# A change to a kernel

A Trainium2 kernel in raw Bass. Each change is traced through the code before it is run; then its result is given, and at the end why.

## The inputs

From the reference program:

~~~python
D_MODEL = 1024
BATCH = 1
SEQ = 512
DEPTH = 1
DEC_BATCH = 8
DEC_SEQ = 4
PAST_LEN = 4096
PAGE_SIZE = 128
ML_HEADS = 4
ML_DQK = 128
ML_DV = 256
ML_CHUNK = 128
GM_GROUPS = 4
GM_DG = 256
GM_CHUNK = 128
MOE_GROUPS = 4
MOE_PER_GROUP = 8
MOE_EXPERTS = MOE_GROUPS * MOE_PER_GROUP
MOE_TOPK = 2
MOE_HIDDEN = 256
EPS = 1e-6
SPLITS = (ML_HEADS * ML_DQK, ML_HEADS * ML_DQK, ML_HEADS * ML_DV, ML_HEADS * ML_DV, ML_HEADS, ML_HEADS, GM_GROUPS * GM_DG, GM_GROUPS * GM_DG, D_MODEL, D_MODEL)
IN_WIDTH = 2 * ML_HEADS * ML_DQK + 2 * ML_HEADS * ML_DV + 2 * ML_HEADS + 2 * GM_GROUPS * GM_DG + 2 * D_MODEL
kernel_name = 'hybrid_mlstm_gmlp_hmoe_step'
_drawn_inputs = setup_inputs
def setup_inputs(seed: int = 0) -> dict:
    key = jax.random.key(seed)
    ks = jax.random.split(key, 28)
    f32 = jnp.float32
    def nrm(k, shape, scale):
        return scale * jax.random.normal(k, shape, f32)
    mw = ML_HEADS * ML_DV
    gw = GM_GROUPS * GM_DG
    return {
        'x_prompt': nrm(ks[0], (BATCH, SEQ, D_MODEL), 1.0),
        'x_sample': nrm(ks[1], (DEC_BATCH, DEC_SEQ, D_MODEL), 1.0),
        'state_mlstm_C': nrm(ks[2], (DEPTH, DEC_BATCH, ML_HEADS, ML_DV, ML_DQK), 0.05),
        'state_mlstm_n': nrm(ks[3], (DEPTH, DEC_BATCH, ML_HEADS, ML_DQK), 0.5),
        'state_mlstm_m': nrm(ks[4], (DEPTH, DEC_BATCH, ML_HEADS), 1.0),
        'norm_mix_g': 1.0 + nrm(ks[5], (DEPTH, D_MODEL), 0.02),
        'w_in': nrm(ks[6], (DEPTH, D_MODEL, IN_WIDTH), D_MODEL ** -0.5),
        'ml_b_i': nrm(ks[7], (DEPTH, ML_HEADS), 0.5),
        'ml_b_f': 3.0 + nrm(ks[8], (DEPTH, ML_HEADS), 0.5),
        'ml_norm_g': 1.0 + nrm(ks[9], (DEPTH, ML_HEADS, ML_DV), 0.02),
        'gm_norm_g': 1.0 + nrm(ks[10], (DEPTH, GM_GROUPS, GM_DG), 0.02),
        'gm_ws': nrm(ks[11], (DEPTH, GM_GROUPS, GM_CHUNK, GM_CHUNK), 0.5 * GM_CHUNK ** -0.5),
        'gm_bs': 1.0 + nrm(ks[12], (DEPTH, GM_GROUPS, GM_CHUNK), 0.1),
        'p_a': nrm(ks[13], (DEPTH, mw, D_MODEL), mw ** -0.5),
        'p_b': nrm(ks[14], (DEPTH, gw, D_MODEL), gw ** -0.5),
        'w_out': nrm(ks[15], (DEPTH, D_MODEL, D_MODEL), D_MODEL ** -0.5),
        'norm_ffn_g': 1.0 + nrm(ks[16], (DEPTH, D_MODEL), 0.02),
        'rc_w': nrm(ks[17], (DEPTH, D_MODEL, MOE_GROUPS), D_MODEL ** -0.5),
        'rc_b': nrm(ks[18], (DEPTH, MOE_GROUPS), 0.01),
        'rf_w': nrm(ks[19], (DEPTH, MOE_GROUPS, D_MODEL, MOE_PER_GROUP), D_MODEL ** -0.5),
        'rf_b': nrm(ks[20], (DEPTH, MOE_GROUPS, MOE_PER_GROUP), 0.01),
        'e_wg': nrm(ks[21], (DEPTH, MOE_EXPERTS, D_MODEL, MOE_HIDDEN), D_MODEL ** -0.5),
        'e_wu': nrm(ks[22], (DEPTH, MOE_EXPERTS, D_MODEL, MOE_HIDDEN), D_MODEL ** -0.5),
        'e_wd': nrm(ks[23], (DEPTH, MOE_EXPERTS, MOE_HIDDEN, D_MODEL), MOE_HIDDEN ** -0.5),
        'final_norm_g': 1.0 + nrm(ks[24], (D_MODEL,), 0.02),
    }
def setup_inputs(seed=0):
    import zlib
    import numpy as np
    out = dict(_drawn_inputs(seed))
    spreads = {}
    factors = {'ml_norm_g': 9.662,
     'gm_norm_g': 8.609,
     'rc_b': 5.517,
     'rf_b': 4.31,
     'final_norm_g': 8.109,
     'norm_ffn_g': 2.756}
    for name, (base, spread) in spreads.items():
        noise = np.random.default_rng([zlib.crc32(name.encode()), seed]).standard_normal(out[name].shape)
        drawn = base * np.exp(spread * noise) if base else spread * noise
        out[name] = __import__('jax').numpy.asarray(drawn.astype(out[name].dtype))
    for name, factor in factors.items():
        out[name] = (out[name] * factor).astype(out[name].dtype)
    return out
~~~

## The kernel

This version passes the check below. Parts that the changes do not touch are left out, as marked.

~~~python
from contextlib import ExitStack
import numpy as np
import concourse.bass as bass
from concourse import mybir
ALU = mybir.AluOpType
ACT = mybir.ActivationFunctionType
F32 = mybir.dt.float32
F32R = mybir.dt.float32r
I32 = mybir.dt.int32
U32 = mybir.dt.uint32
AX = mybir.AxisListType.X
D = 1024
NP_TOK, NB, NL = 512, 8, 4
NS = NB * NL
T = NS + NP_TOK
HALF = T // 2
NCH = NP_TOK // 128
H, DQK, DV = 4, 128, 256
KC = D // 128
NE, NG, NPG, EH = 32, 4, 8, 256
EPS = 1e-6
CAP = 64
MAXK = T // CAP
NOV = (2 * T) // CAP
NBLK = NE + NOV
BIG = 1.0e30
COL = {"q": 0, "k": 512, "v": 1024, "og": 2048, "gates": 3072, "u": 3080, "gv": 4104, "ga": 5128, "gb": 6152}
NTILE = NCH + 1
UE = 2048
RING = 4
def tok_cols(t):
    return NS + 128 * t if t < NCH else 0
def rows(t):
    return 128 if t < NCH else NS
BLOCKS = ([("q", j) for j in range(4)] + [("k", j) for j in range(4)] + [("gates", 0)]
# ... lines 36 to 39 left out
NBK = len(BLOCKS)
AT = {b: i for i, b in enumerate(BLOCKS)}
BY_ACT = ("q", "k", "v", "gv", "u", "gb", "og", "ga", "gates")
WO0 = AT[("wo", 0)]
X_ORDER = (0, 1, KC, 2, 3, 4, 5, 6, 7)
SIDE = {i: [] for i in range(NBK)}
def _place_side_steps():
    def place(block, *steps):
        SIDE[block] += [step + (0,) * (3 - len(step)) for step in steps]
# ... lines 49 to 72 left out
STEPS = [s for i in range(NBK) for s in SIDE[i]]
SN = {s: n for n, s in enumerate(STEPS)}
def hands(step):
    kind, what, j = step
    if kind == "tr":
        return (1, 1) if what == "gv" and j % 2 else (0, 0)
    return {"rows": (2, 0), "mix": (0, 0), "s_pre": (2, 1), "s_c": (1, 0), "s_den": (1, 0), "s_ss": (0, 0),
            "ml1": (2, 1), "ml2": (1, 0), "ml3": (0, 0), "c_out": (0, 0)}[kind]
def evacs(kind, j):
    if kind == "pa" and j == 7:
        return 8, 10
    if kind == "wo":
        return 0, NTILE if j % 8 == 7 else 0
    return {"q": (1, 0), "k": (1, 0), "v": (1, 0), "gv": (1, 0), "gates": (1, 0), "u": (2, 2), "og": (2, 2),
            "gb": (1, 1), "ga": (1, 1), "pb": (0, 1), "pa": (0, 2)}[kind]
HA, HD, _a, _d = {}, {}, 0, 0
for _s in STEPS:
    HA[_s], HD[_s] = _a, _d
    _a, _d = _a + hands(_s)[0], _d + hands(_s)[1]
EA, ED, _a, _d = [], [], 0, 0
# ... lines 93 to 98 left out
ROOTS = [s for s in STEPS if s[0] in ("s_ss", "ml3")]
RN = {s: n for n, s in enumerate(ROOTS)}
def build(nc, x_prompt, x_sample, state_C, state_n, state_m, norm_mix_g, w_in, ml_b_i, ml_b_f, ml_norm_g,
# ... lines 102 to 105 left out
    def at(name, shape, dt, offset):
        return nc.alloc_sbuf_tensor_at(name, shape, dt, offset=offset)[:]
    def take(name, shape, dt=F32):
        place[name] = cur[0]
        cur[0] += (4 * int(np.prod(shape[1:])) + 31) // 32 * 32
        return at(name, shape, dt, place[name])
# ... lines 112 to 124 left out
    CT = take("CT", [128, H, DV])
# ... lines 126 to 143 left out
    E = take("E", [128, 8, 512])
# ... lines 145 to 158 left out
    xn_dram = nc.dram_tensor("xn_rows", (T, D), F32).ap()
    slot_dram = nc.dram_tensor("slot_rows", (NBLK * CAP, D), F32).ap()
# ... lines 161 to 163 left out
    def put(zone_name, name, shape, dt=F32):
        z = zone[zone_name]
        o = (z[0] + 31) // 32 * 32
        z[0] = o + 4 * int(np.prod(shape[1:]))
        assert z[0] <= z[1], (name, zone_name)
        return at(name, shape, dt, o)
    eraw = ([put("I", f"eraw{i}", [128, UE]) for i in range(3)] + [put("E", f"eraw{i}", [128, UE]) for i in range(3, 6)]
            + [put("A", "eraw6", [128, UE])] + [put("C", f"eraw{i}", [128, UE]) for i in range(7, 11)]
            + [put("B", "eraw11", [128, UE])])
# ... lines 173 to 194 left out
    GT = put("I", "GT", [128, 2, NTILE])
    triS = put("A", "triS", [128, 128])
    OH = put("B", "OH", [128, 2, NTILE, NE])
    RK = put("B", "RK", [128, NTILE + 1, NE])
    Lg = put("B", "Lg", [128, NTILE, NG + NE])
    W1 = put("B", "W1", [128, NTILE, NE])
    CW = put("B", "CW", [128, NCH, NE])
    OT = put("B", "OT", [128, 2, NTILE, NE])
# ... lines 203 to 206 left out
    VI = put("B", "VI", [CAP, NBLK])
    CO = put("B", "CO", [1, NOV, NE])
    ctx = ExitStack()
    with ctx:
        Z = ctx.enter_context(nc.psum_tensor("Z", [128, 2, 2, 512], F32))[:]
        M = ctx.enter_context(nc.psum_tensor("M", [128, 4, 512], F32))[:]
        def sem(name):
            return ctx.enter_context(nc.semaphore(name))
# ... lines 215 to 230 left out
        z_done = sem("z_done")
        ev_act = sem("ev_act")
        ev_dve = sem("ev_dve")
        side_mm = sem("side_mm")
        side_act = sem("side_act")
        side_dve = sem("side_dve")
        side_end = sem("side_end")
# ... lines 238 to 242 left out
        out_st = sem("out_st")
        root_in = sem("root_in")
# ... lines 245 to 265 left out
        ew_in = [sem(f"ew_in{i}") for i in range(3 * RING)]
# ... lines 267 to 285 left out
        N_MOE = 1 + NG + 3
        N_MISC = 8
        def cpiece(ap, i):
            h, vh, bh = i // 4, i // 2 % 2, i % 2
            return ap[0, 4 * bh:4 * bh + 4, h, 128 * vh:128 * vh + 128, :].rearrange("b v d -> v b d")
        CIN = [E[:, 3, :], E[:, 4, :], E[:, 6, :]]
        CTS = [E[:, 7, :], E[:, 2, :]]
        KWM = E[0:NS, 1, :]
        KWS = E[0:NS, 5, :]
        def bank(c):
            return Z[:, c // 2, c % 2, :] if c < 4 else M[:, c - 4, :]
        def zz(t):
            return Z[:, t % 2, :, 0:HALF]
        def two(ap):
            return ap.rearrange("p (a b) -> p a b", a=2)
        def weight_src(i):
            kind, j = BLOCKS[i]
            if kind == "wo":
                half, q = j // 8, j % 8
                return w_out[0, 128 * q:128 * q + 128, 512 * half:512 * half + 512]
            if kind in ("pa", "pb"):
                w = p_a if kind == "pa" else p_b
                return w[0].rearrange("(c p) n -> p c n", p=128)[:, :, 128 * j:128 * j + 128]
            c0 = COL[kind] + 128 * j
            return w_in[0].rearrange("(c p) n -> p c n", p=128)[:, :, c0:c0 + 128]
        def bank_up(k):
            return Z[:, k, 0, 0:4 * CAP]
        def bank_xt():
            return Z[:, 0, 1, :]
        def bank_out(k):
            return M[0:CAP, 2 * k:2 * k + 2, :]
        def each_block(eng, body):
            for b in (0, 1):
                body(b, b)
            with eng.Fori(1, NE // 2 - 1) as i:
                for k in range(2):
                    body(i * 2 + k, k)
            for b in (NE - 2, NE - 1):
                body(b, b % 2)
        def one(ap, e):
            return ap[e] if isinstance(e, int) else ap[bass.ds(e, 1)].rearrange("o a b -> (o a) b")
        def up_rows(w, e):
            return one(w[0], e).rearrange("(p c) n -> p (c n)", c=KC)
        def down_rows(w, e):
            return one(w[0], e).rearrange("(j p) n -> p j n", p=128)
        def slot_rows(b):
            return slot_dram[bass.ds(b * CAP, CAP), :]
        def wsize(i):
            return 512 if BLOCKS[i][0] == "wo" else KC * 128
        block = ctx.enter_context(nc.Block())
        @block.sync
        def _(sp):
            for t in range(NTILE):
                src = x_prompt[0, 128 * t:128 * t + 128, :] if t < NCH else x_sample.rearrange("b t d -> (b t) d")
                sp.dma_start(xtok[0:rows(t), t, :], src).then_inc(x_in[t], 16)
            for i in range(NBK):
                if i >= 3:
                    sp.wait_ge(w_lo, i - 2)
                n = wsize(i)
                dst = wraw[:, i % 3, 0:n]
                if n != 512:
                    dst = dst.rearrange("p (c n) -> p c n", c=KC)
                sp.dma_start(dst, weight_src(i)).then_inc(raw_in[i % 3], 16)
            sp.wait_ge(side_end, len(STEPS))
            sp.wait_ge(ev_dve, ED[AT[("og", 7)] + 1])
            def load_expert(b, k, part):
                src = (up_rows(e_wg, b), up_rows(e_wu, b), down_rows(e_wd, b))[part]
                dst = eraw[3 * k + part]
                if part == 2:
                    dst = dst.rearrange("p (j n) -> p j n", j=2)
                sp.dma_start(dst, src).then_inc(ew_in[3 * k + part], 16)
            for u in range(3 * RING):
                if u == 7:
                    sp.wait_ge(z_done, AT[("pa", 7)] + 1)
                if u == 11:
                    sp.wait_ge(z_done, NBK)
                load_expert(u // 3, u // 3, u % 3)
            with sp.Fori(1, NE // RING) as i:
                for k in range(RING):
                    b = i * RING + k
                    sp.wait_ge(up_done, b - (RING - 1))
                    load_expert(b, k, 0)
                    load_expert(b, k, 1)
                    sp.wait_ge(down_done, b - (RING - 1))
                    load_expert(b, k, 2)
            sp.wait_ge(routed, 1)
            sp.wait_ge(down_done, NE)
            n_ov = sp.value_load(ctl[0:1, NOV:NOV + 1], min_val=0, max_val=NOV)
            with sp.If(n_ov > 0):
                with sp.Fori(0, n_ov) as o:
                    e = sp.value_load(ctl[0:1, bass.ds(o, 1)], min_val=0, max_val=NE - 1)
                    sp.wait_ge(down_done, o + NE)
                    sp.dma_start(eraw[0], up_rows(e_wg, e)).then_inc(o_w, 16)
                    sp.dma_start(eraw[1], up_rows(e_wu, e)).then_inc(o_w, 16)
                    sp.dma_start(eraw[2].rearrange("p (j n) -> p j n", j=2), down_rows(e_wd, e)).then_inc(o_w, 16)
            for t in range(NTILE):
                sp.wait_ge(f_out, t + 1)
                dst = y_p[0, 128 * t:128 * t + 128, :] if t < NCH else y_s.rearrange("b t d -> (b t) d")
                sp.dma_start(dst, yg[0:rows(t), t, :]).then_inc(out_y, 16)
            sp.wait_ge(out_y, 16 * NTILE)
        @block.gpsimd
        def _(pool):
            n = [0]
            def step(ins):
                ins.then_inc(pool_step, 1)
                n[0] += 1
                pool.wait_ge(pool_step, n[0])
            pool.dma_start(gB, norm_mix_g[0:1, :].partition_broadcast(128)).then_inc(g_in, 16)
            step(nc.gpsimd.memset(ident, 0.0))
            step(nc.gpsimd.affine_select(out=ident, in_=ident, compare_op=ALU.not_equal, fill=1.0, base=0,
                                         pattern=[[-1, 128]], channel_multiplier=1))
            step(nc.gpsimd.memset(ones, 1.0))
            step(nc.gpsimd.affine_select(out=tri, in_=ones, compare_op=ALU.is_ge, fill=0.0, base=0,
                                         pattern=[[1, 128]], channel_multiplier=-1))
            step(nc.gpsimd.affine_select(out=selb, in_=ones[0:NS, 0:NB], compare_op=ALU.is_ge, fill=0.0, base=0,
                                         pattern=[[-NL, NB]], channel_multiplier=1))
# ... lines 402 to 428 left out
            def c_load(i):
                pool.dma_start(CIN[i % 3].rearrange("v (b d) -> v b d", b=4), cpiece(state_C, i)) \
                    .then_inc(c_in[i % 3], 16)
            def c_store(i):
                pool.dma_start(cpiece(C_s, i), CIN[i % 3].rearrange("v (b d) -> v b d", b=4)) \
                    .then_inc(c_st[i % 3], 16)
            def c_out_pieces():
                for h in range(H):
                    pool.dma_start(C_p[0, 0, h].rearrange("(v p) d -> p v d", p=128),
                                   E[:, h // 2, 256 * (h % 2):256 * (h % 2) + 256]
                                   .rearrange("p (v d) -> p v d", v=2)).then_inc(out_st, 16)
                pool.dma_start(n_p[0, 0], E[0:H, 2, 0:128]).then_inc(out_st, 16)
            for s in STEPS:
                over = SN[s] + 1
                kind, what, j = s
                if kind == "s_c":
                    k = what
                    pool.wait_ge(side_end, SN[s])
                    if k >= 2:
                        c_store(k - 2)
# ... lines 449 to 452 left out
                    if k == 16:
                        pool.wait_ge(side_end, over)
                        c_store(15)
                        for i in range(3):
                            pool.wait_ge(c_st[i], 16 * (6 if i == 0 else 5))
                        nc.gpsimd.memset(sm[0:1, 60:61], 0.0).then_inc(c_free, 1)
                elif kind == "tr" and what == "gv" and j == 7:
                    pool.wait_ge(side_end, over)
                    pool.dma_start(v_s[0].rearrange("b t g d -> (b t) (g d)"), xtok[0:NS, NCH, :]).then_inc(out_st, 16)
                elif kind == "rows":
                    pool.wait_ge(side_end, over)
                    pool.dma_start(m_s[0].rearrange("b h -> h b"), rws[:, 3, NL - 1:NS:NL],
                                   allow_slow_non_contiguous=True).then_inc(out_st, 16)
                    pool.dma_start(m_p.rearrange("o b h -> h (o b)"), rws[:, 3, T - 1:T]).then_inc(out_st, 16)
                elif kind == "s_pre":
                    pool.wait_ge(side_end, over)
                    c_load(0)
                elif kind == "s_den":
                    pool.wait_ge(side_end, over)
                    pool.dma_start(n_s[0].rearrange("b h d -> b (h d)"), n0s).then_inc(out_st, 16)
                elif kind == "c_out" and what == 1:
                    pool.wait_ge(side_end, over)
                    c_out_pieces()
            pool.dma_start(xres[:, 0:NCH, :], x_prompt[0].rearrange("(t p) d -> p t d", p=128)).then_inc(xr_in, 16)
            pool.dma_start(xres[0:NS, NCH, :], x_sample.rearrange("b t d -> (b t) d")).then_inc(xr_in, 16)
            pool.wait_ge(out_st, 16 * 9)
            pool.wait_ge(side_end, len(STEPS))
            nc.gpsimd.memset(nst, 1.0).then_inc(n_set, 1)
            pool.dma_start(rw[:, :, 0:NG], rc_w[0].rearrange("(c p) n -> p c n", p=128),
# ... lines 482 to 490 left out
            nc.gpsimd.iota(tok1, pattern=[[128, NTILE]], base=1, channel_multiplier=1,
                           allow_small_or_imprecise_dtypes=True)
            pool.wait_ge(z_done, AT[("pa", 7)] + 1)
            pool.wait_ge(ev_act, EA[WO0])
            pool.wait_ge(ev_dve, ED[WO0])
            pool.dma_start(gffn, norm_ffn_g.partition_broadcast(128)).then_inc(moe_consts, 16)
            nc.gpsimd.affine_select(out=triS, in_=ones, compare_op=ALU.is_gt, fill=0.0, base=0,
                                    pattern=[[1, 128]], channel_multiplier=-1).then_inc(moe_made, 1)
            pool.wait_ge(z_done, NBK)
            for k in range(2):
                nc.gpsimd.memset(xg[k], 0.0).then_inc(xg_made, 1)
# ... lines 502 to 505 left out
            for t in range(NTILE):
                pool.wait_ge(n_xn, t + 1)
                pool.dma_start(xn_dram[128 * t:128 * t + rows(t), :], xn[0:rows(t), t, :]).then_inc(xn_st, 16)
            pool.wait_ge(xn_st, 16 * NTILE)
            pool.wait_ge(zeroed, 16)
            pool.wait_ge(routed, 1)
            def gather(b, k):
                if not (isinstance(b, int) and b < 2):
                    pool.wait_ge(xt_done, b - 1)
                step_r(nc.gpsimd.tensor_copy(idx1[k], idx[:, bass.ds(b, 1)]), b + 1)
                nc.gpsimd.indirect_dma_start(xg[k], None, xn_dram, bass.IndirectOffsetOnAxis(idx1[k], 0),
                                             bounds_check=T - 1, oob_is_err=False).then_inc(rows_in[k], 16)
            def step_r(ins, count):
                ins.then_inc(idx_step, 1)
                pool.wait_ge(idx_step, count)
                nc.gpsimd.tensor_tensor(stat[0:1, 23:24], ones[0:1, 0:1], ones[0:1, 0:1], ALU.mult)
# ... lines 522 to 538 left out
        def transpose(out, in_, k):
            return nc.tensor.transpose(out, in_, ident[0:k, 0:k])
        @block.tensor
        def _(pe):
# ... lines 543 to 554 left out
            def position_weights(i):
                if i == 0:
                    pe.wait_ge(misc_in, 16 * N_MISC)
                    pe.wait_ge(x_lo, KC + 1)
                    for g in range(NG):
                        last = transpose(M[:, 3, 128 * g:128 * g + 128], wsraw[:, g, :], 128)
                    last.then_inc(ws_tr, 1)
                elif i == 1:
                    pe.wait_ge(ws_made, 1)
                    nc.tensor.matmul(M[0:NS, 0, 0:NG * NL], rep4, ws4, start=True, stop=True).then_inc(ws_tr, 1)
            def multiply(i):
                kind = BLOCKS[i][0]
                ah, al = (Hh, Hl) if kind in ("pa", "pb") else (Xh, Xl)
                if kind == "pb":
                    pe.wait_ge(ev_dve, ED[AT[("u", 7)] + 1])
                if kind == "pa":
                    pe.wait_ge(ev_dve, ED[AT[("og", 7)] + 1])
                hi = wh[:, i % 2, :].rearrange("p (c n) -> p c n", c=KC)
                lo = wl[:, i % 2, :].rearrange("p (c n) -> p c n", c=KC)
                steps = SIDE[i]
                at_piece = {KC * (m + 1) // (len(steps) + 1): st for m, st in enumerate(steps)}
                assert len(at_piece) == len(steps)
                for c in range(KC):
                    if i == 0:
                        pe.wait_ge(x_lo, max(3, c + 2))
                    if c in at_piece:
                        side(at_piece[c])
                    for f in range(2):
                        cols = slice(HALF * f, HALF * f + HALF)
                        z = zz(i)[:, f, :]
                        nc.tensor.matmul(z, hi[:, c, :], ah[:, c, cols], start=c == 0, stop=False)
                        nc.tensor.matmul(z, hi[:, c, :], al[:, c, cols], start=False, stop=False)
                    for f in range(2):
                        cols = slice(HALF * f, HALF * f + HALF)
                        last = nc.tensor.matmul(zz(i)[:, f, :], lo[:, c, :], ah[:, c, cols], start=False,
                                                stop=c == KC - 1)
                last.then_inc(z_done, 1)
            def multiply_out(i):
                half, q = BLOCKS[i][1] // 8, BLOCKS[i][1] % 8
                if half == 0:
                    pe.wait_ge(ev_dve, ED[WO0] - (3 if q < 7 else 0))
                for t in range(NTILE):
                    g = NTILE * half + t
                    out = bank((g + 2) % 8)
                    if q == 0 and g >= 8:
                        pe.wait_ge(ev_dve, ED[WO0 + 7] + 1 + g - 8)
                    cols = slice(tok_cols(t), tok_cols(t) + 128)
                    nc.tensor.matmul(out, Xh[:, q, cols], wh[:, i % 2, 0:512], start=q == 0, stop=False)
                    nc.tensor.matmul(out, Xl[:, q, cols], wh[:, i % 2, 0:512], start=False, stop=False)
                    last = nc.tensor.matmul(out, Xh[:, q, cols], wl[:, i % 2, 0:512], start=False, stop=q == 7)
                last.then_inc(z_done, 1)
            def rows_of(bank, lhs, rhs, n):
                for h in range(H):
                    nc.tensor.matmul(bank[:, n * h:n * h + n], lhs(h), rhs(h), start=True, stop=True)
            def side(step):
                kind, what, j = step
                n = SN[step]
                if n:
                    pe.wait_ge(side_end, n)
                if kind == "tr":
                    pe.wait_ge(ev_act, EA[AT[(what, j)]] + 1)
                    src = kT[:, j, :] if what == "k" else ev[:, AT[(what, j)] % 2, :]
                    for t in range(NCH):
                        transpose(M[:, 0, 128 * t:128 * t + 128], src[:, NS + 128 * t:NS + 128 * t + 128], 128)
                    last = transpose(M[0:NS, 1, 0:128], src[:, 0:NS], 128)
                elif kind == "rows":
                    pe.wait_ge(ev_act, EA[AT[("gates", 0)]] + 1)
                    for f in range(2):
                        last = nc.tensor.matmul(M[0:H, f, 0:HALF], ident[0:2 * H, H:2 * H],
                                                ev[0:2 * H, AT[("gates", 0)] % 2, HALF * f:HALF * f + HALF],
                                                start=True, stop=True)
                elif kind == "mix":
                    g = what // 2
                    for c in range(NCH):
                        nc.tensor.matmul(M[:, 0, 128 * c:128 * c + 128], xtok[:, c, 128 * what:128 * what + 128],
                                         wsT[:, g, :], start=True, stop=True)
                    last = nc.tensor.matmul(M[:, 1, 0:NS], xtok[0:NS, NCH, 128 * what:128 * what + 128],
                                            wsS[:, g, :], start=True, stop=True)
                elif kind == "s_pre":
                    rows_of(M[:, 0, :], lambda h: selh[:, h, :], lambda h: rws[:, 2, 0:NS], NS)
                    rows_of(M[:, 0, 4 * NS:], lambda h: selh[:, h, :], lambda h: m0s, NB)
                    rows_of(M[:, 1, :], lambda h: selh[:, h, :], lambda h: rws[:, 3, 0:NS], NS)
                    rows_of(M[0:NS, 2, :], lambda h: kT[:, h, 0:NS], lambda h: qT[:, h, 0:NS], NS)
                    transpose(M[0:NS, 3, 0:H], rws[:, 0, 0:NS], H)
                    transpose(M[0:NS, 3, H:2 * H], rws[:, 4, 0:NS], H)
                    transpose(M[0:NB, 3, 64:64 + H], rws[:, 4, NS:NS + NB], H)
                    for h in range(H):
                        last = transpose(M[:, 3, 16 + NB * h:16 + NB * h + NB], n0s[:, 128 * h:128 * h + 128], NB)
                elif kind == "s_c":
                    if what < 16:
                        pe.wait_ge(c_in[what % 3], 16 * (what // 3 + 1))
                        for b in range(4):
                            last = transpose(M[:, 0, 128 * b:128 * b + 128],
                                             CIN[what % 3][:, 128 * b:128 * b + 128], 128)
                    if what > 0:
                        i = what - 1
                        h, vh, bh = i // 4, i // 2 % 2, i % 2
# ... lines 652 to 655 left out
                        for b in range(4):
                            c0 = 16 * bh + NL * b
                            nc.tensor.matmul(num[:, c0:c0 + NL], CTS[i % 2][:, 128 * b:128 * b + 128],
                                             E[:, 0, 128 + NS * h + c0:128 + NS * h + c0 + NL], start=False,
                                             stop=bh == 1 and b == 3)
                        last = nc.tensor.matmul(M[:, 1, :], v, KWM, start=True, stop=True)
                elif kind == "s_den":
# ... lines 663 to 701 left out
            for i in range(NBK):
                if 2 <= i < WO0:
                    pe.wait_ge(ev_act, EA[i - 1])
                    pe.wait_ge(ev_dve, ED[i - 1])
                pe.wait_ge(w_lo, i + 1)
                if i >= WO0:
# ... lines 708 to 731 left out
            RB = M[:, 1, :]
# ... lines 733 to 747 left out
            last.then_inc(r_idx, 1)
            def tokens_by_feature(src):
                s = src.rearrange("q (p c) -> q p c", c=KC)
                for c in range(KC):
                    out = bank_xt()[:, CAP * c:CAP * c + CAP]
                    last = nc.tensor.matmul(out, s[:, :, c], ident[0:CAP, 0:CAP], start=True, stop=True) if c == 0 \
                        else transpose(out, s[:, :, c], CAP)
                return last
            def up(k, x, raws):
                for gu in range(2):
                    w = raws[gu].rearrange("p (c n) -> p c n", c=KC)
                    for j in range(2):
                        z = bank_up(k)[:, CAP * (2 * gu + j):CAP * (2 * gu + j) + CAP]
                        for c in range(KC):
                            last = nc.tensor.matmul(z, w[:, c, 128 * j:128 * j + 128], x[:, c, :], start=c == 0,
                                                    stop=c == KC - 1)
                return last
            def down(k, h, raw):
                for f in range(2):
                    for j in range(2):
                        last = nc.tensor.matmul(bank_out(k)[:, f, :], h[:, j, :],
                                                raw[:, D * j + 512 * f:D * j + 512 * f + 512], start=j == 0, stop=j == 1)
                return last
            def up_of(b, r, landed):
                pe.wait_ge(xt_ready, b + 1)
                pe.wait_ge(ew_in[3 * r], landed)
                pe.wait_ge(ew_in[3 * r + 1], landed)
                up(r % 2, xT[r % 2], eraw[3 * r:3 * r + 2]).then_inc(up_done, 1)
            def tokens_of(b, k, landed):
                pe.wait_ge(rows_in[k], landed)
                if not (isinstance(b, int) and b < 1):
                    pe.wait_ge(xt_ready, b)
                tokens_by_feature(xg[k]).then_inc(xt_done, 1)
            def down_of(b, r, landed):
                pe.wait_ge(h_ready, b + 1)
                pe.wait_ge(ew_in[3 * r + 2], landed)
                if not (isinstance(b, int) and b < 2):
                    pe.wait_ge(y_copied, b - 1)
                down(r % 2, hT[r % 2], eraw[3 * r + 2]).then_inc(down_done, 1)
            pe.wait_ge(routed, 1)
            tokens_of(0, 0, 16)
# ... lines 789 to 808 left out
            with pe.If(n_ov > 0):
                with pe.Fori(0, n_ov) as o:
# ... lines 811 to 813 left out
                    pe.wait_ge(o_w, o * 48 + 48)
                    up(0, xT[0], eraw[0:2]).then_inc(up_done, 1)
                    pe.wait_ge(h_ready, o + (NE + 1))
                    pe.wait_ge(y_copied, o + NE)
                    down(0, hT[0], eraw[2]).then_inc(down_done, 1)
        @block.scalar
        def _(act):
            n = [0]
            def step(ins):
                ins.then_inc(a_step, 1)
                n[0] += 1
                act.wait_ge(a_step, n[0])
            A = nc.scalar.activation
            def split(i):
                act.wait_ge(raw_in[i % 3], 16 * (i // 3 + 1))
                if i >= 2:
                    act.wait_ge(z_done, i - 1)
                m = wsize(i)
                A(wh[:, i % 2, 0:m], wraw[:, i % 3, 0:m], ACT.Copy).then_inc(w_hi, 1)
            def root(x, k):
                act.wait_ge(root_in, k + 1)
                step(A(x, x, ACT.Ln, bias=epsc[0:x.shape[0], :]))
                A(x, x, ACT.Exp, scale=-0.5).then_inc(root_out, 1)
# ... lines 837 to 849 left out
            def squares(half):
                act.wait_ge(n_set, 1)
                for t in range(NTILE):
                    r = rows(t)
                    act.wait_ge(ev_dve, ED[WO0 + 7 + 8 * half] + t + 1)
                    x = xres[0:r, t, 512 * half:512 * half + 512]
                    A(sq[0:r, :], x, ACT.Square, accum_out=nst[0:r, half, t:t + 1]).then_inc(n_ss, 1)
                    act.wait_ge(n_ss, NTILE * half + t + 1)
            def evacuate(i):
# ... lines 859 to 864 left out
                if kind == "pa" and j == 7:
                    for c in range(KC):
                        act.wait_ge(ev_dve, ED[i] if c < 7 else ED[i] + 9)
                        if c == 0:
                            act.wait_ge(z_done, AT[("ga", 7)] + 1)
                        A(Xh[:, c, :], sumT[:, c, :], ACT.Copy).then_inc(ev_act, 1)
                    return
                if kind in ("pa", "pb"):
                    return
                act.wait_ge(z_done, i + 1)
                if kind == "q":
                    A(two(qT[:, j, :]), zz(i), ACT.Copy, scale=float(DQK) ** -0.5).then_inc(ev_act, 1)
                elif kind == "k":
                    A(two(kT[:, j, :]), zz(i), ACT.Copy).then_inc(ev_act, 1)
                else:
                    if i >= 2:
                        act.wait_ge(ev_dve, ED[i] if BLOCKS[i - 1][0] in ("pa", "pb") else ED[i - 1])
                    if kind in ("v", "gv", "gates"):
                        before = BLOCKS[i - 2]
                        tr = ("rows", 0, 0) if before[0] == "gates" else ("tr",) + before
                        if tr in SN:
                            act.wait_ge(side_mm, SN[tr] + 1)
                        func = ACT.Gelu_apprx_tanh if kind == "gv" else ACT.Copy
                        r = 2 * H if kind == "gates" else 128
                        A(two(e[0:r]), zz(i)[0:r], func).then_inc(ev_act, 1)
                    elif kind == "u":
                        if j < 2:
                            act.wait_ge(side_mm, SN[("tr", "gv", 6 + j)] + 1)
                        A(two(e), zz(i), ACT.Gelu_apprx_tanh).then_inc(ev_act, 1)
                        act.wait_ge(ev_dve, ED[i] + 1)
                        A(Hh[:, j, :], e, ACT.Copy).then_inc(ev_act, 1)
                    elif kind in ("gb", "ga"):
                        A(two(e), zz(i), ACT.Tanh, scale=0.5).then_inc(ev_act, 1)
                    elif kind == "og":
                        A(two(e), zz(i), ACT.Tanh, scale=0.5).then_inc(ev_act, 1)
                        act.wait_ge(ev_dve, ED[i] + 1)
                        act.wait_ge(z_done, AT[("pb", 7)] + 1)
                        A(Hh[:, j, :], e, ACT.Copy).then_inc(ev_act, 1)
            def side(st):
                kind, what, j = st
                a, d = HA[st], HD[st]
                if hands(st)[0] == 0 and st not in RN:
                    return
                act.wait_ge(side_mm, SN[st] + 1)
                if kind == "tr":
                    act.wait_ge(side_dve, d + 1)
                    g = j // 2
                    for t in range(NTILE):
                        r = rows(t)
                        last = A(gjunk[0:r, :], xtok[0:r, t, 256 * g:256 * g + 256], ACT.Square,
                                 accum_out=gst[0:r, t:t + 1])
                        if t < NTILE - 1:
                            step(last)
                    last.then_inc(side_act, 1)
                elif kind == "s_ss":
                    root(E[:, 1, 0:128], RN[st])
                elif kind == "ml3":
                    root(E[:, 0, :], RN[st])
                elif kind == "rows":
                    step(A(two(rws[:, 1, :]), M[0:H, 0:2, 0:HALF], ACT.Identity, bias=gbias[:, 1:2]))
                    A(rws[:, 0, :], ev[0:H, AT[("gates", 0)] % 2, :], ACT.Identity, bias=gbias[:, 0:1]) \
                        .then_inc(side_act, 1)
                    step(A(rws[:, 4, :], rws[:, 1, :], ACT.Abs))
                    step(A(rws[:, 4, :], rws[:, 4, :], ACT.Exp, scale=-1.0))
                    A(rws[:, 4, :], rws[:, 4, :], ACT.Ln, bias=1.0).then_inc(side_act, 1)
                elif kind == "s_pre":
                    A(E[:, 0, 384:512], M[:, 1, 0:128], ACT.Exp, scale=-1.0)
                    act.wait_ge(side_dve, d + 1)
                    A(E[0:NS, 0, 0:128], E[0:NS, 0, 0:128], ACT.Exp, scale=-1.0)
                    A(E[:, 0, 128:256], E[:, 0, 128:256], ACT.Exp).then_inc(side_act, 1)
                    A(sm[0:NS, 4:8], sm[0:NS, 4:8], ACT.Exp)
                    A(sm[0:NB, 48:52], sm[0:NB, 48:52], ACT.Exp)
                    A(sm[:, 96:128], sm[:, 96:128], ACT.Exp).then_inc(side_act, 1)
                elif kind == "s_c":
                    if what < 16:
                        A(CTS[what % 2], M[:, 0, :], ACT.Copy).then_inc(side_act, 1)
                    else:
                        A(CTS[0][:, 0:1], sm[:, 0:1], ACT.Copy).then_inc(side_act, 1)
                elif kind == "s_den":
                    act.wait_ge(c_free, 1)
                    A(E[:, 6, 0:256], M[:, 2, 0:256], ACT.Copy)
                    A(E[:, 6, 256:512], M[:, 2, 0:256], ACT.Square).then_inc(side_act, 1)
                elif kind == "ml1":
                    A(E[:, 4, :], M[:, 1, :], ACT.Exp, scale=-1.0)
                    act.wait_ge(side_dve, d + 1)
                    A(E[:, 0, :], E[:, 0, :], ACT.Exp, scale=-1.0)
                    A(sm[:, 4:12], sm[:, 4:12], ACT.Exp).then_inc(side_act, 1)
                    for h in range(H):
                        last = A(E[:, 1, 128 * h:128 * h + 128], M[:, 0, 128 * h:128 * h + 128], ACT.Exp,
                                 scale=-1.0, bias=sm[:, 12 + h:13 + h])
                    last.then_inc(side_act, 1)
                elif kind == "ml2":
                    A(E[:, 2:4, :], M[:, 0:2, :], ACT.Copy)
                    A(E[:, 0:2, :], M[:, 0:2, :], ACT.Square).then_inc(side_act, 1)
            for i in range(NBK):
                if i + 1 < NBK:
                    split(i + 1)
                for s in SIDE[i]:
                    side(s)
                evacuate(i)
            squares(1)
            for t in range(NTILE):
                r = rows(t)
                act.wait_ge(n_tr, t + 1)
                if t >= 2:
                    act.wait_ge(n_log, t - 1)
                A(xnT[t % 2][:, :, 0:r], Z[:, t % 2, :, :].rearrange("p a (c n) -> p (a c) n", n=128)[:, :, 0:r],
                  ACT.Copy).then_inc(n_ev, 1)
            act.wait_ge(r_exp_in, 1)
            A(rt[:, 0:25], rt[:, 0:25], ACT.Exp).then_inc(r_exp_out, 1)
            def silu_of(b, k):
                act.wait_ge(up_done, b + 1)
                if not (isinstance(b, int) and b < 2):
                    act.wait_ge(h_ready, b - 1)
                A(sil[k], bank_up(k)[:, 0:2 * CAP], ACT.Silu).then_inc(sil_ready, 1)
            def out_of(b, k, stored=None):
                act.wait_ge(down_done, b + 1)
                if stored is not None:
                    act.wait_ge(y_st[k], stored)
                A(yout[k].rearrange("q (f n) -> q f n", f=2), bank_out(k), ACT.Copy).then_inc(y_copied, 1)
                act.wait_ge(y_copied, b + 1)
                act.dma_start(slot_rows(b), yout[k]).then_inc(y_st[k], 16)
            act.wait_ge(routed, 1)
# ... lines 988 to 1019 left out
        def _(dve):
            n = [0]
            V = nc.vector
            def step(ins):
                ins.then_inc(v_step, 1)
                n[0] += 1
                dve.wait_ge(v_step, n[0])
            def split(i):
                dve.wait_ge(w_hi, i + 1)
                m = wsize(i)
                V.tensor_tensor(wl[:, i % 2, 0:m], wraw[:, i % 3, 0:m], wh[:, i % 2, 0:m].bitcast(F32),
                                ALU.subtract).then_inc(w_lo, 1)
            def root_of(x, inv):
                y, u = newt[0:x.shape[0], 0, 0:x.shape[1]], newt[0:x.shape[0], 1, 0:x.shape[1]]
                step(V.tensor_scalar(x, x, inv, EPS, ALU.mult, ALU.add))
                step(V.tensor_scalar(y.bitcast(I32), x.bitcast(I32), -0.5, float(0x5f3759df), ALU.mult, ALU.add))
                for k in range(4):
                    step(V.tensor_tensor(u, y, y, ALU.mult))
                    step(V.scalar_tensor_tensor(u, u, -0.5, x, ALU.mult, ALU.mult))
                    out = x if k == 3 else y
                    step(V.scalar_tensor_tensor(out, u, 1.5, y, ALU.add, ALU.mult))
# ... lines 1041 to 1070 left out
            def hm(c, h, vh):
                if c == NCH:
                    return vtok[:, NCH, NS * (H * vh + h):NS * (H * vh + h) + NS]
                return vtok[:, c, 128 * (H * vh + h):128 * (H * vh + h) + 128]
            def evacuate(i):
                kind, j = BLOCKS[i]
                e = ev[:, i % 2, :]
                if kind == "u":
                    dve.wait_ge(ev_act, EA[i] + 1)
                    V.tensor_tensor(e, e, mixT[:, j, :], ALU.mult).then_inc(ev_dve, 1)
                    dve.wait_ge(ev_act, EA[i] + 2)
                    V.tensor_tensor(Hl[:, j, :], e, Hh[:, j, :].bitcast(F32), ALU.subtract).then_inc(ev_dve, 1)
                elif kind in ("gb", "ga"):
                    dve.wait_ge(ev_act, EA[i] + 1)
                    V.tensor_scalar(e, e, 0.5, 0.5, ALU.mult, ALU.add).then_inc(ev_dve, 1)
                elif kind == "pb":
                    dve.wait_ge(z_done, i + 1)
                    dve.wait_ge(ev_dve, ED[i])
                    if j == 0:
                        dve.wait_ge(out_st, 16 * 3)
                    V.tensor_tensor(two(sumT[:, j, :]), zz(i), two(ev[:, (i - 1) % 2, :]), ALU.mult) \
                        .then_inc(ev_dve, 1)
                elif kind == "pa":
                    g = ev[:, (i - 1) % 2, :]
                    d0 = ED[i]
                    def rest(c):
                        dve.wait_ge(ev_act, EA[i] + c + 1)
                        V.tensor_tensor(Xl[:, c, :], sumT[:, c, :], Xh[:, c, :].bitcast(F32), ALU.subtract) \
                            .then_inc(ev_dve, 1)
                    if j == 7:
                        for c in range(KC - 1):
                            rest(c)
                        d0 += KC - 1
                    dve.wait_ge(z_done, i + 1)
                    dve.wait_ge(ev_dve, d0)
                    V.tensor_tensor(two(g), zz(i), two(g), ALU.mult).then_inc(ev_dve, 1)
                    dve.wait_ge(ev_dve, d0 + 1)
                    V.tensor_tensor(sumT[:, j, :], sumT[:, j, :], g, ALU.add).then_inc(ev_dve, 1)
                    if j == 7:
                        rest(KC - 1)
                elif kind == "og":
# ... lines 1112 to 1118 left out
                    V.scalar_tensor_tensor(e[:, 0:NS], e[:, 0:NS], mlg[:, h, vh:vh + 1], hm(NCH, h, vh),
                                           ALU.mult, ALU.mult).then_inc(ev_dve, 1)
                    dve.wait_ge(ev_act, EA[i] + 2)
                    V.tensor_tensor(Hl[:, j, :], e, Hh[:, j, :].bitcast(F32), ALU.subtract).then_inc(ev_dve, 1)
                elif kind == "wo":
                    half, q = j // 8, j % 8
                    if q < 7:
                        return
                    dve.wait_ge(z_done, i + 1)
                    dve.wait_ge(xr_in, 32)
                    for t in range(NTILE):
# ... lines 1130 to 1132 left out
                        xs = xres[0:r, t, 512 * half:512 * half + 512]
                        V.tensor_tensor(xs, xs, out[0:r, :], ALU.add).then_inc(ev_dve, 1)
            def normalise(st, R, NUM, S, out, w):
                step(V.scalar_tensor_tensor(S, M[:, 3, 0:w], 1.0 / DV, R, ALU.mult, ALU.mult))
                V.tensor_tensor(S, S, R, ALU.mult).then_inc(root_in, 1)
                dve.wait_ge(root_out, RN[st] + 1)
                step(V.tensor_tensor(S, S, R, ALU.mult))
                return V.tensor_tensor(out, NUM, S.unsqueeze(1).broadcast_to([128, 2, w]), ALU.mult)
            def side(st):
                kind, what, j = st
                a, d = HA[st], HD[st]
                dve.wait_ge(side_mm, SN[st] + 1)
                if kind == "tr":
                    dst, w = (ktok, 512) if what == "k" else (vtok, D) if what == "v" else (xtok, D)
                    V.tensor_copy(dst[:, 0:NCH, 128 * j:128 * j + 128], M[:, 0, :].rearrange("p (t n) -> p t n", t=NCH))
                    last = V.tensor_copy(dst[0:NS, NCH, 128 * j:128 * j + 128], M[0:NS, 1, 0:128])
                    if hands(st)[0]:
                        last.then_inc(side_dve, 1)
                        dve.wait_ge(side_act, a + 1)
                        g = j // 2
                        root_of(gst, 1.0 / 256)
# ... lines 1154 to 1158 left out
                elif kind == "rows":
                    LI, LF, MM, mm, tmp = (rws[:, r, :] for r in range(5))
                    dve.wait_ge(side_act, a + 2)
                    step(V.scalar_tensor_tensor(LF, LF, 0.0, tmp, ALU.min, ALU.subtract))
                    zero = CT[0:H, 0, 0:128]
# ... lines 1164 to 1191 left out
                elif kind == "s_pre":
# ... lines 1193 to 1202 left out
                    V.tensor_tensor(sm[:, 96:128], sm[:, 128:160], Mb[:, :, NL - 1], ALU.subtract) \
                        .then_inc(side_dve, 1)
                    dve.wait_ge(side_act, a + 2)
                    P = E[0:NS, 0, 0:128].rearrange("p (h t) -> p h t", h=H)
                    step(V.tensor_tensor(P, P, btri.unsqueeze(1).broadcast_to([NS, H, NS]), ALU.mult))
# ... lines 1208 to 1216 left out
                elif kind == "s_c":
                    dve.wait_ge(side_act, a + 1)
                    if what > 0:
                        i = what - 1
# ... lines 1221 to 1232 left out
                elif kind == "s_den":
                    R = E[:, 0, 384:512]
                    step(V.tensor_tensor(R, M[:, 3, 0:128], R, ALU.max))
                    step(V.scalar_tensor_tensor(R, M[:, 3, 0:128], -1.0, R, ALU.mult, ALU.max))
                    V.reciprocal(R, R)
                    dve.wait_ge(side_act, a + 1)
                    for h in range(H):
                        x = n0s[:, 128 * h:128 * h + 128]
# ... lines 1241 to 1245 left out
                elif kind == "ml1":
# ... lines 1247 to 1250 left out
                    ML = M[:, 0, 127:512:128]
# ... lines 1252 to 1256 left out
                    m0 = sm[:, 56:60] if what == 0 else sm[:, 52:56]
                    V.tensor_tensor(sm[:, 8:12], m0, ML, ALU.subtract).then_inc(side_dve, 1)
                    dve.wait_ge(side_act, a + 1)
                    P = E[:, 0, :].rearrange("p (h t) -> p h t", h=H)
                    step(V.tensor_tensor(P, P, tri.unsqueeze(1).broadcast_to([128, H, 128]), ALU.mult))
                    V.tensor_tensor(E[:, 0, :], E[:, 0, :], M[:, 2, :], ALU.mult)
                    for h in range(H):
                        V.tensor_scalar(E[:, 5, 128 * h:128 * h + 128], ktok[:, what, 128 * h:128 * h + 128],
                                        sm[:, 4 + h:5 + h], None, ALU.mult)
                    dve.wait_ge(side_act, a + 2)
                    seg = slice(NS + 128 * what, NS + 128 * what + 128)
                    V.tensor_copy(sm[:, 52:56], M[:, 1, 127:512:128])
# ... lines 1269 to 1273 left out
                elif kind == "ml2":
                    R = E[:, 4, :]
                    step(V.tensor_tensor(R, M[:, 2, :], R, ALU.max))
                    step(V.scalar_tensor_tensor(R, M[:, 2, :], -1.0, R, ALU.mult, ALU.max))
                    dve.wait_ge(side_act, a + 1)
                    last = V.reciprocal(R, R)
                elif kind == "ml3":
# ... lines 1281 to 1287 left out
                else:
                    last = V.tensor_copy(E[:, what, :], M[:, 0, :])
                    if what == 1:
                        last = V.tensor_copy(E[0:H, 2, 0:128], M[0:H, 1, 0:128])
                last.then_inc(side_end, 1)
                dve.wait_ge(side_end, SN[st] + 1)
            for i in range(NBK):
                if i + 1 < NBK:
# ... lines 1296 to 1316 left out
            G = Lg[:, :, 0:NG]
            fine = Lg[:, :, NG:nw].rearrange("p t (g e) -> p t g e", g=NG)
            cur_rt = [32]
            def tmp(*shape):
                m = int(np.prod(shape))
                o = cur_rt[0]
                cur_rt[0] += m
                assert cur_rt[0] <= 512
                ap = rt[:, o:o + m]
                if len(shape) == 2:
                    ap = ap.rearrange("p (a b) -> p a b", a=shape[0])
                return ap
            def spread(x, m):
                return x.unsqueeze(2).broadcast_to([128, x.shape[1], m])
            def first_max(x, m, mx, hot, work):
                step(V.tensor_reduce(mx, x, AX, ALU.max))
                step(V.tensor_tensor(work, x, spread(mx, m), ALU.is_ge))
                step(V.tensor_tensor(work, work, w8[:, NPG - m:NPG].unsqueeze(1).broadcast_to([128, NTILE, m]), ALU.mult))
                best = tmp(NTILE)
                step(V.tensor_reduce(best, work, AX, ALU.max))
                step(V.tensor_tensor(hot, work, spread(best, m), ALU.is_equal))
# ... lines 1338 to 1383 left out
            def pick(out, x):
                step(V.tensor_tensor(OT, OH, x, ALU.mult))
                step(V.tensor_reduce(out.rearrange("p (j t) -> p j t", j=2), OT, AX, ALU.add))
# ... lines 1387 to 1421 left out
            def tokens(k):
                return V.tensor_copy(xT[k], bank_xt().rearrange("p (c n) -> p c n", c=KC))
            def gated(k):
                return V.tensor_tensor(hT[k].rearrange("p j n -> p (j n)"), sil[k], bank_up(k)[:, 2 * CAP:4 * CAP], ALU.mult)
            def tokens_of(b, k):
                dve.wait_ge(xt_done, b + 1)
                if not (isinstance(b, int) and b < 2):
                    dve.wait_ge(up_done, b - 1)
                tokens(k).then_inc(xt_ready, 1)
            def gated_of(b, k):
                dve.wait_ge(sil_ready, b + 1)
                if not (isinstance(b, int) and b < 2):
                    dve.wait_ge(down_done, b - 1)
                gated(k).then_inc(h_ready, 1)
# ... lines 1436 to 1468 left out
_INS = ["x_prompt", "x_sample", "state_mlstm_C", "state_mlstm_n", "state_mlstm_m", "norm_mix_g", "w_in", "ml_b_i",
        "ml_b_f", "ml_norm_g", "gm_norm_g", "gm_ws", "gm_bs", "p_a", "p_b", "w_out", "norm_ffn_g", "rc_w", "rc_b",
        "rf_w", "rf_b", "e_wg", "e_wu", "e_wd", "final_norm_g"]
_OUTS = [(1, NP_TOK, D), (NB, NL, D), (1, 1, H, DV, DQK), (1, 1, H, DQK), (1, 1, H), (1, NB, H, DV, DQK),
         (1, NB, H, DQK), (1, NB, H), (1, NB, NL, 4, 256)]
def kernel(**inputs):
# ... lines 1475 to 1478 left out
    for name in _INS:
        a = np.ascontiguousarray(inputs[name])
        arrays[f"in_{name}"] = a
        args.append(nc.dram_tensor(f"in_{name}", a.shape, mybir.dt.from_np(a.dtype), kind="ExternalInput").ap())
    for i, shape in enumerate(_OUTS):
        args.append(nc.dram_tensor(f"out_{i}", shape, F32, kind="ExternalOutput").ap())
# ... lines 1485 to 1488 left out
~~~

## The check

Each version is built for the chip and then run in the instruction-level simulator with its race detector on. The run must end, and the outputs must be finite and agree with the reference within bounds. A version can fail by a data race, a semaphore race, a deadlock, NaN or inf, wrong values, a read of memory that it has not written, or a refusal by the build. The simulator fills memory that was never written with NaN and refuses most reads of bytes that still belong to an earlier tile.

## Change 1, to the kernel above

~~~diff
--- before.py
+++ after.py
@@ -338,6 +338,24 @@
             for t in range(NTILE):
                 src = x_prompt[0, 128 * t:128 * t + 128, :] if t < NCH else x_sample.rearrange("b t d -> (b t) d")
                 sp.dma_start(xtok[0:rows(t), t, :], src).then_inc(x_in[t], 16)
+            def load_expert(b, k, part):
+                src = (up_rows(e_wg, b), up_rows(e_wu, b), down_rows(e_wd, b))[part]
+                dst = eraw[3 * k + part]
+                if part == 2:
+                    dst = dst.rearrange("p (j n) -> p j n", j=2)
+                sp.dma_start(dst, src).then_inc(ew_in[3 * k + part], 16)
+            def ahead(u):
+                if u == 0:
+                    sp.wait_ge(side_end, len(STEPS))
+                    sp.wait_ge(ev_dve, ED[AT[("og", 7)] + 1])
+                if u == 7:
+                    sp.wait_ge(z_done, AT[("pa", 7)] + 1)
+                if u == 11:
+                    sp.wait_ge(z_done, NBK)
+                load_expert(u // 3, u // 3, u % 3)
+            ahead_at = {AT[("ga", 2)] + 2 * u: u for u in range(7)}
+            ahead_at.update({WO0 + 4 + 2 * u: 7 + u for u in range(4)})
+            assert max(ahead_at) < NBK
             for i in range(NBK):
                 if i >= 3:
                     sp.wait_ge(w_lo, i - 2)
@@ -346,20 +364,9 @@
                 if n != 512:
                     dst = dst.rearrange("p (c n) -> p c n", c=KC)
                 sp.dma_start(dst, weight_src(i)).then_inc(raw_in[i % 3], 16)
-            sp.wait_ge(side_end, len(STEPS))
-            sp.wait_ge(ev_dve, ED[AT[("og", 7)] + 1])
-            def load_expert(b, k, part):
-                src = (up_rows(e_wg, b), up_rows(e_wu, b), down_rows(e_wd, b))[part]
-                dst = eraw[3 * k + part]
-                if part == 2:
-                    dst = dst.rearrange("p (j n) -> p j n", j=2)
-                sp.dma_start(dst, src).then_inc(ew_in[3 * k + part], 16)
-            for u in range(3 * RING):
-                if u == 7:
-                    sp.wait_ge(z_done, AT[("pa", 7)] + 1)
-                if u == 11:
-                    sp.wait_ge(z_done, NBK)
-                load_expert(u // 3, u // 3, u % 3)
+                if i in ahead_at:
+                    ahead(ahead_at[i])
+            ahead(3 * RING - 1)
             with sp.Fori(1, NE // RING) as i:
                 for k in range(RING):
                     b = i * RING + k
@@ -609,7 +616,14 @@
             def side(step):
                 kind, what, j = step
                 n = SN[step]
-                if n:
+                before = STEPS[n - 1] if n else None
+                if before and before[0] == "rows":
+                    pe.wait_ge(side_act, HA[before] + 1)
+                elif before and before[0] == "tr" and hands(before)[0]:
+                    pe.wait_ge(side_dve, HD[before] + 1)
+                elif before and before[0] == "ml3":
+                    pe.wait_ge(root_in, RN[before] + 1)
+                elif before:
                     pe.wait_ge(side_end, n)
                 if kind == "tr":
                     pe.wait_ge(ev_act, EA[AT[(what, j)]] + 1)
@@ -945,6 +959,7 @@
                     A(E[:, 6, 0:256], M[:, 2, 0:256], ACT.Copy)
                     A(E[:, 6, 256:512], M[:, 2, 0:256], ACT.Square).then_inc(side_act, 1)
                 elif kind == "ml1":
+                    act.wait_ge(side_end, SN[st])
                     A(E[:, 4, :], M[:, 1, :], ACT.Exp, scale=-1.0)
                     act.wait_ge(side_dve, d + 1)
                     A(E[:, 0, :], E[:, 0, :], ACT.Exp, scale=-1.0)
~~~

### Trace

1. Hunks in order.
 - sync, first: defines `load_expert` and `ahead(u)` before the weight loop; touches `eraw[u]`, `ew_in[u]`, `side_end`, `ev_dve`, `z_done`.
 - sync, second: the eleven first expert loads move into the loop at `ahead_at`; unit 11 stays after it.
 - tensor `side`: the wait on `side_end` becomes `side_act`, `side_dve` or `root_in` after `rows`, odd `tr gv` and `ml3` steps; touches PSUM M.
 - scalar `ml1`: adds `act.wait_ge(side_end, SN[st])` ahead of the write of `E[:, 4, :]`.

2. Indices. `pa` uses `ev[:, (i - 1) % 2, :]` as its gate, so each `ga` j stands directly before `pa` j. With ga 2 at block g, ga 3 is g+2, ga 7 is g+10, pa 7 is g+11, and WO0 is g+12 if wo follows at once. Units 0 to 6 go out at ga 2, ga 3, ga 4, ga 5, ga 6, ga 7 and WO0; units 7 to 10 at WO0+4, +6, +8, +10. Unit 11 follows the loop. Wo has 16 blocks, so the assertion holds. Every unit from 0 to 11 is loaded once and each `ew_in` gets 16, the count for the first round.

3. Can the sync queue block itself? At ga 2 it waits for `side_end` = `len(STEPS)` and for og 7's second `ev_dve`. Weights up to ga 2 are issued by then. Should a step be placed in a block beyond ga 2, the tensor engine would never reach it, since w_lo needs the raw weights. The placement is in the left-out `_place_side_steps`. The og evacuation reads vtok, which ml3's steps fill, so most steps must come earlier; for `c_out` nothing printed decides. Unit 7 waits for z_done of pa 7 with weights to WO0+4 already issued, which is satisfiable. Unit 11 comes after all weights.

4. Tensor side waits, after `rows`. The matmuls write `M[0:H, 0:2]`. ScalarE reads M in the stepped Identity, then writes LI with `.then_inc(side_act, 1)`. The new wait is `HA[before] + 1`, so the M read has finished. Should the successor read what VectorE still computes in rws (an `s_pre`), it would race; the successor depends on the left-out placement. A `tr` successor touches only M banks 0 and 1 and `ev`/`kT`.

5. After odd `tr gv`. VectorE copies M 0 and M 1 into xtok, the second copy carrying `side_dve`. The next PE step may overwrite M 0 and 1 once that copy completes; the queue is strict FIFO, and both copies precede the count. A `mix` that reads the group's normalised xtok directly afterwards would be early, because normalisation follows `side_dve`. For mix 0, group 0 was normalised under tr gv 1; VectorE waits `side_end` of each step before the next, so any later tr's `side_dve` covers it. Whether mix 6 directly follows tr gv 7 is not printed.

6. After `ml3`. `normalise` reads `M[:, 3, 0:w]` in a stepped instruction, then increments root_in. The wait `RN[before] + 1` therefore frees bank 3. NUM and R lie in E by the ml2 lines, as far as printed. ScalarE would otherwise overwrite `E[:, 4, :]` and `E[:, 0, :]` for the next ml1 while VectorE still multiplies by R; the added `side_end` wait for all SN[st] earlier steps closes that. VectorE itself signals the end of ml3 before it waits on ml1, so no cycle arises.

7. Now the removed position of the expert loads. Which orders came with it? Formerly unit 0 stood after the whole weight loop, whose last trip waits `w_lo` ≥ NBK-3, i.e. 13 wo blocks split. w_lo needs w_hi, which ScalarE issues in its program order. ScalarE's `squares(0)` needs the sums after wo 7 (`ED[WO0 + 7 + 8 * half] + t + 1`) and opens with `act.wait_ge(n_set, 1)`. Its call is in left-out lines of `evacuate`, but if it stands soon after wo 7, late w_hi counts follow it. n_set is raised by `nc.gpsimd.memset(nst, 1.0)` only after `pool.wait_ge(out_st, 16 * 9)`.

8. What do those nine stores read? v_s, m_s, m_p, n_s, four C_p pieces and n_p: nine, agreeing with the constant. `c_out_pieces` reads `E[:, h // 2, ...]`, so E rows 0 and 1, and `E[0:H, 2, 0:128]`. It is issued after `side_end` of c_out 1. The write at issue: `eraw3` to `eraw5` are put in zone "E", 3 × 8192 = 24576 bytes per partition, while E holds 8 × 512 × 4 = 16384. As the first put there, eraw3 lies at the zone's start; the zone bounds are left out, but a zone of that name and size overlaying E is what its reuse indicates. If it starts at E, eraw3 covers rows 0 to 3, all that the C_p and n_p stores read.

9. Does any wait order unit 3 after those stores now? Unit 3 is issued at ga 5. Its waits are unit 0's: `side_end` all, which orders VectorE's copies into E, and og 7's `ev_dve`. side_end is raised by VectorE's copy and says nothing of the DMA that reads the copy. The other printed wait on out_st, `dve.wait_ge(out_st, 16 * 3)` at pb 0, asks for three counts, not nine. n_set comes into play only from wo onward. The weight wait at ga 5 reaches only w_lo of two blocks back, ahead of every wo block. The pool's stores run on its own queue, the expert load on the sync queue; the Trainium skill on DMA states that nothing orders DMAs across the engines, and that a completion semaphore is what orders them. So the DMA write of eraw3 and the DMA reads of E rows 0 and 1 are unordered.

10. Unit 6 (zone A) has a similar loosening. The pool guards its own zone A writes by z_done of pa 7, `EA[WO0]` and `ED[WO0]`; unit 6 at WO0 has only unit 0's waits and w_lo = WO0-2. Its bytes start the zone, and what lay there is left out, so this remains open. Units 7 to 11 keep explicit z_done waits.

11. Weighing. The tensor and scalar hunks close as far as the printed lines go; a deadlock by placement is possible but unsupported. The strongest fault is the early load into E beside the C_p and n_p stores, whose order came only from the old position after the wo weights. It rests on the zone starting in E's first rows. In time the stores may well finish before, but a race detector judges by order. The forecast is a data race.

Verdict before the run: it fails with a data race (chance of passing: 30 in 100).

### Result

The version failed with a data race.

~~~text
RaceCondition: Single-core race (core 0)
WRITE(eraw4_98) without proper synchronization with prior op READ(E_80) that updates out_st to 144, but this WRITE only waited on out_st >= 48. Both are SDMA packets (numbered per (queue, engine) ring, over the whole run, in the order their producers registered them): prior is packets on SWDGE queue 0 (qPoolDynamic) engines 0,1,2,3 (#49 on engine 0); current is packets on HWDGE queue of SP (qSPDynamicHW) engines 0,1,2,3,4,5,6,7,8,9,10,11,12,13,14,15 (#79 on engine 0): different DMA queues, and nothing but a waited semaphore orders packets across queues. Remedy: wait the earlier DMA's semaphore [cut]
Prior Instruction I-585 :  PL DMACopy out=[dt.float32@out_3_set:[[128, 4], [1, 128]]] in=[dt.float32@E_80_set+1024:[[4096, 4], [1, 128]]] queue=qPoolDynamic mode=Copy oob_is_err=True cce_op=AluOpType.bypass single_packet=False ant_dge_precooked=False  update:S[out_st]+=16
Current Instruction I-301 :  SP DMACopy out=[dt.float32@eraw4_98_set:[[2048, 128], [1, 2048]]] in=[dt.float32@in_e_wu_set+262144:[[2048, 128], [1, 2048]]] queue=qSPDynamicHW mode=Copy oob_is_err=True cce_op=AluOpType.bypass single_packet=False ant_dge_precooked=True  update:S[ew_in4]+=16
~~~

## Trying a fix

Step 9 found it. The prior read, raising out_st to 144, is the n_p store from E row 2; the write is unit 4, eraw4, inheriting only out_st >= 48. Unit 0 needs all nine stores. Step 10's gap at unit 6 likely needs the pool's zone A waits.

~~~diff
--- before.py
+++ after.py
@@ -347,7 +347,10 @@
             def ahead(u):
                 if u == 0:
+                    sp.wait_ge(out_st, 16 * 9)
                     sp.wait_ge(side_end, len(STEPS))
                     sp.wait_ge(ev_dve, ED[AT[("og", 7)] + 1])
-                if u == 7:
+                if u == 6:
+                    sp.wait_ge(ev_act, EA[WO0])
+                    sp.wait_ge(ev_dve, ED[WO0])
                     sp.wait_ge(z_done, AT[("pa", 7)] + 1)
                 if u == 11:
~~~

Nine stores make 144, so every early expert write follows all reads of E by them. The stores need only side steps already awaited, so no cycle arises. Unit 6 now waits until pa 7 is multiplied and evacuated; weights through WO0 are already issued, which also closes no cycle. Units 7 to 10 inherit those waits. A hidden overlap in the unprinted zones or a later semaphore complaint remains possible, but less likely than a pass. Chance of passing: 82 in 100.

The patched version passed the check.

The run confirms that the patch cures the reported race; the patched version was not run on a chip. "The stores need only side steps already awaited" is false: the new `out_st` wait stands before `side_end`'s, though no cycle follows. "Unit 0 needs all nine stores" is not borne out for unit 0 itself, whose `eraw0` lies in zone I: the run shows the need only for `eraw4`, over `E`. Unit 6's waits are a guess at left-out lines and give up its load's overlap with pa 7; no run tested them alone.

## Why change 1 failed

A waited semaphore is what orders DMAs on different queues, as the message says, and the completion semaphore of the earlier DMA itself is the remedy that it and the Trainium skill on DMA give; `side_end` marks VectorE's copy into `E`, not the DMA that reads it. Before the change, late wo weights likely carried the order, through `squares(0)` (its call is left out), `n_set` and the pool's wait for nine stores. On a chip an early load could put weights into `n_p`; several blocks lie between, so a hit is unlikely (not run).

The trace in hindsight. Step 9 decided it: all of `side_end` says nothing of the store DMAs, and the path carries three `out_st` counts.

Step 8 guessed the zone's start, and its premise "If it starts at E" is false, so eraw3 does not cover rows 0 to 3. `eraw4` would then begin 8192 bytes in, at row 4; the message has it over row 2 (4096 bytes in), so the zone starts before `E`. Step 11 is false in the same way where it says that the fault rests on the zone starting in E's first rows. The reported load is unit 4 at ga 6, not unit 3. Step 9 is false in "w_lo of two blocks back": `sp.wait_ge(w_lo, i - 2)` reaches block i - 3. Step 6 is false about `E[:, 0, :]`: ScalarE's write of it in ml1 already stands behind `act.wait_ge(side_dve, d + 1)`, which VectorE raises in ml1, after the end of ml3; only the write of `E[:, 4, :]` needed the added wait.

Steps 3, 4 and 5 left doubts on unseen lines; the patched version keeps that code, so the simulator raised no objection there. On step 10's doubt about unit 6, the first run names no fault there, and the patched version adds waits at that place. Step 7 rested on the unseen `squares(0)` call.

To carry over. When a load into reused SBUF moves earlier, list the waits it got only by standing after a loop, and check that the load still follows the completion of each DMA on another queue that reads those bytes, here by its full completion count, waited for directly or through another engine's wait that the load follows; the semaphore of the compute that filled them does not stand in for it.
